# A change to a kernel

A Trainium2 kernel in Tile. Each change is traced through the code before it is run; then its result is given, and at the end why.

## The inputs

From the reference program:

~~~python
D_MODEL = 1024
BATCH = 1
SEQ = 1024
DEPTH = 1
CHUNK = 64
CONV_CH = D_MODEL // 2
CONV_WIDTH = 31
RET_HEADS = 8
RET_DV = (D_MODEL // 2) // RET_HEADS
RET_DK = RET_DV // 2
D_MIX = CONV_CH + RET_HEADS * RET_DV
N_MEM = 256
XATTN_HEADS = 4
XATTN_HEAD_DIM = D_MODEL // XATTN_HEADS
D_FF = 4 * D_MODEL
ROPE_BASE = 10000.0
EPS = 1e-6
IN_SPLITS = (CONV_CH, CONV_CH, RET_HEADS * RET_DK, RET_HEADS * RET_DK, RET_HEADS * RET_DV, RET_HEADS * RET_DV)
D_IN = sum(IN_SPLITS)
GRID_W = 64
CTX_LEN = 256
N_HEADS = 8
N_KV_HEADS = 2
HEAD_DIM = 64
GQA_GROUP = N_HEADS // N_KV_HEADS
ATT_WIDTH = N_HEADS * HEAD_DIM
KV_WIDTH = N_KV_HEADS * HEAD_DIM
CONV_WIDTH_2 = D_MODEL - ATT_WIDTH
CONV_GROUPS = 8
CONV_K = 3
WINDOW = 128
BLOCK = 128
ROPE_THETA = 10000.0
N_EXPERTS = 16
EC_CAPACITY_FACTOR = 2
D_EXPERT = 1024
IN_WIDTH = ATT_WIDTH + 2 * KV_WIDTH + 3 * CONV_WIDTH_2
_drawn_inputs = setup_inputs
def setup_inputs(seed=0):
    out = dict(first_inputs(seed))
    for name, value in second_inputs(seed + 1).items():
        if name != "x":
            out[name + "_2"] = value
    return out
def setup_inputs(seed=0):
    import zlib
    import numpy as np
    out = dict(_drawn_inputs(seed))
    spreads = {}
    factors = {'norm_mix_w': 2.868,
     'conv_b': 3.204,
     'conv_ln_w': 5.297,
     'conv_ln_b': 6.616,
     'ret_gn_w': 6.232,
     'norm_xattn_w': 8.0,
     'norm_mem_w': 8.0,
     'norm_mlp_w': 3.073,
     'ctx_2': 3.867,
     'b_ada_2': 4.615,
     'sink_2': 8.0,
     'g_ffn_2': 3.066}
    for name, (base, spread) in spreads.items():
        noise = np.random.default_rng([zlib.crc32(name.encode()), seed]).standard_normal(out[name].shape)
        drawn = base * np.exp(spread * noise) if base else spread * noise
        out[name] = __import__('jax').numpy.asarray(drawn.astype(out[name].dtype))
    for name, factor in factors.items():
        out[name] = (out[name] * factor).astype(out[name].dtype)
    return out
~~~

## The kernel

This version passes the check below. Parts that the changes do not touch are left out, as marked.

~~~python
import math
from contextlib import ExitStack
import numpy as np
import concourse.bass as bass
import concourse.tile as tile
from concourse import mybir
from concourse._compat import with_exitstack
F32 = mybir.dt.float32
F32R = mybir.dt.float32r
BF = mybir.dt.bfloat16
I32 = mybir.dt.int32
U32 = mybir.dt.uint32
AF = mybir.ActivationFunctionType
OP = mybir.AluOpType
AX = mybir.AxisListType
EPS = 1e-6
MLP_CHUNKS = [2, 2] + [4] * 7
D = 1024
S = 1024
HALF = 512
NEG = -1.0e30
INV_FREQ = [1.0, 0.5623413324356079, 0.3162277638912201, 0.17782793939113617,
# ... lines 23 to 27 left out
def tile_kernel(ctx: ExitStack, tc: tile.TileContext, d, out, stop=None, dbg=None):
    nc = tc.nc
    pe, act, dve, pool = nc.tensor, nc.scalar, nc.vector, nc.gpsimd
    cst = ctx.enter_context(tc.tile_pool(name="cst", bufs=1))
    ty = ctx.enter_context(tc.tile_pool(name="ty", bufs=1))
    sb = ctx.enter_context(tc.tile_pool(name="sb", bufs=1))
    psum = ExitStack()
    ps = [psum.enter_context(tc.tile_pool(name="psA", bufs=1, space=bass.MemoryType.PSUM))]
    def new_psum(name):
        psum.close()
        ps[0] = psum.enter_context(tc.tile_pool(name=name, bufs=1, space=bass.MemoryType.PSUM))
    ctx.callback(psum.close)
    dr = ctx.enter_context(tc.tile_pool(name="dr", bufs=1, space=bass.MemoryType.DRAM))
    cnt = [0]
    def nm(s):
        cnt[0] += 1
        return f"{s}_{cnt[0]}"
    def R(i, shape, dt=F32, name="r"):
        return sb.tile(shape, dt, tag=f"R{i}", bufs=1, name=nm(name))
    def T(i, shape, dt=F32, name="t"):
        return sb.tile(shape, dt, tag=f"T{i}", bufs=1, name=nm(name))
    def B(i, name="b"):
        return ps[0].tile([128, 512], F32, tag=f"B{i}", bufs=1, name=nm(name))
    class Ring:
        def __init__(self, items):
            self.items, self.n = list(items), 0
        def __call__(self):
            self.n += 1
            return self.items[(self.n - 1) % len(self.items)]
    tn = {}
    ty.tile([128, 72], F32, name="pad")
    def tiny(shape, role=None, ring=32):
        n = tn.get(role, 0)
        tn[role] = n + 1
        return ty.tile(shape, F32, tag=f"y{role or ''}{n % ring}", bufs=1, name=nm("y"))
    cst.tile([128, 16], F32, name="pad")
    ident = cst.tile([128, 128], F32, name="ident")
    with tc.high_priority(offset=3900):
        nc.sync.dma_start(ident, d["ident"])
    small = cst.tile([128, 216], F32, name="small")
    with tc.high_priority(offset=3890):
        nc.sync.dma_start(small, d["small"])
    kc = cst.tile([128, 40], F32, name="kc")
# ... lines 71 to 80 left out
    invf = kc[:, 22:38]
    def bcast(t, src, n):
        nc.sync.dma_start(t, bass.AP(tensor=src.tensor, offset=src.offset, ap=[[0, 128], [1, n]]))
        return t
    def bc(i, src, n=1024):
        return bcast(R(i, [128, n], name="bc"), src, n)
    def split(hi, lo, src):
        act.activation(hi, src, AF.Copy)
        dve.tensor_sub(lo, src, hi.bitcast(F32))
    raw_ring = [Ring([("raw", i) for i in range(3)])]
    w_ring = [Ring(range(5))]
    def raw_unit(src):
        pre, i = raw_ring[0]()
        raw = sb.tile([128, 1024], F32, tag=f"{pre}{i}", bufs=1, name=nm("raw"))
        nc.sync.dma_start(raw, src)
        return raw
    def wunits(src, i0, n, ahead=1500):
        res = []
        with tc.high_priority(offset=ahead):
            for u in range(i0, i0 + n):
                raw = raw_unit(src[u])
                w = sb.tile([128, 2, 1024], F32R, tag=f"W{w_ring[0]()}", bufs=1, name=nm("w"))
                split(w[:, 0, :], w[:, 1, :], raw)
                res.append(w)
        return res
    def mm3(out_, l, r, first, last):
        pe.matmul(out_, l[0], r[0], start=first, stop=False)
        pe.matmul(out_, l[0], r[1], start=False, stop=False)
        pe.matmul(out_, l[1], r[0], start=False, stop=last)
    def tm_part(p, lhs, units, k0, first, last):
        n = 2 * len(units)
        for k in range(n):
            w = units[k // 2]
            o = (k % 2) * 512
            mm3(p, lhs(k0 + k), (w[:, 0, o:o + 512], w[:, 1, o:o + 512]), first and k == 0, last and k == n - 1)
    def tm_block(p, lhs, units):
        tm_part(p, lhs, units, 0, True, True)
    def fm_block(p, unit, rhs, n=512):
        for k in range(8):
            mm3(p[:, :n], (unit[:, 0, k * 128:(k + 1) * 128], unit[:, 1, k * 128:(k + 1) * 128]),
                rhs(k), k == 0, k == 7)
    def rsqrt_of(ss, scale, n=1, eps=EPS):
        v = tiny([128, n])
        dve.tensor_scalar(v, ss, scale, eps, op0=OP.mult, op1=OP.add)
        s = tiny([128, n])
        act.activation(s, v, AF.Sqrt)
        r = tiny([128, n])
        dve.reciprocal(r, s)
        a = tiny([128, n])
        dve.tensor_mul(a, r, r)
        dve.tensor_mul(a, a, v)
        dve.tensor_scalar(a, a, -0.5, 1.5, op0=OP.mult, op1=OP.add)
        r2 = tiny([128, n])
        dve.tensor_mul(r2, r, a)
        return r2
    junk = cst.tile([128, 1024], BF, name="junk")
    def sumsq(x):
        ss = tiny([128, 1])
        act.activation(junk, x, AF.Square, accum_out=ss)
        return ss
    def row_rstd(x):
        return rsqrt_of(sumsq(x), 1.0 / D)
    def unit_rows(x):
        dve.tensor_scalar(x, x, row_rstd(x), None, op0=OP.mult)
        return x
    junk2 = T(6, [128, 1024], BF, name="junk2")
    def unit_tiles(xs):
        n = len(xs)
        ss = tiny([128, n])
# ... lines 150 to 161 left out
        return xs
    def scaled(dst, x, r, gain):
        dve.scalar_tensor_tensor(dst, x, r, gain, op0=OP.mult, op1=OP.mult)
        return dst
    tmod = Ring([4, 5, 7])
    def evac_split(hi, lo, p, gain=None, shift=None):
        if gain is None:
            act.activation(hi, p, AF.Copy)
# ... lines 170 to 179 left out
    def col(c, k):
        return None if c is None else c[:, k:k + 1]
    def to_fm(xs, regs, banks, name="hT", gain=None, shift=None):
        res = []
        for k, reg in enumerate(regs):
            p = B(banks(), "ptT")
            for j, x in enumerate(xs):
                pe.transpose(p[:, j * 128:(j + 1) * 128], x[:, k * 128:(k + 1) * 128], ident)
            h = R(reg, [128, 2, 512], F32R, name=name)
            evac_split(h[:, 0, :], h[:, 1, :], p, col(gain, k), col(shift, k))
            res.append(h)
        return res
    def fm_pairs(xs, regs, banks, gain, shift=None):
        res = []
        for kp in range(4):
# ... lines 195 to 206 left out
        return res
    def pair_rhs(hP, sl):
        def f(k):
            h = hP[k // 2]
            return (h[:, k % 2, 0, sl], h[:, k % 2, 1, sl])
        return f
    def fm_one(x, regs, banks, parts=(0, 1), res=None, gain=None, shift=None):
        res = {} if res is None else res
        for kp in parts:
# ... lines 216 to 230 left out
        def f(k):
            h = res[k // 4]
            o = (k % 4) * 128
            return (h[:, 0, o:o + 128], h[:, 1, o:o + 128])
        return f, res
    def tile_of(hT, t):
        half, j = divmod(t, 4)
        def f(k):
            h = hT[half][k]
            return (h[:, 0, j * 128:(j + 1) * 128], h[:, 1, j * 128:(j + 1) * 128])
        return f
    def half_of(hT, half):
        def f(k):
            h = hT[half][k]
            return (h[:, 0, :], h[:, 1, :])
        return f
    def rows(t, n=1):
        return slice(t * 128, (t + n) * 128)
    def dbg_store(name, ap, src):
        if dbg is not None and name in dbg:
            nc.gpsimd.dma_start(dbg[name][ap], src)
    def load(t, src):
        nc.sync.dma_start(t, src)
        return t
    def store(dst, t):
        nc.sync.dma_start(dst, t)
    def dram(shape, name, dt=F32):
        return dr.tile(shape, dt, name=name)
    H = {0: list(range(0, 8)), 1: list(range(8, 16))}
# ... lines 260 to 274 left out
    pos_i = cst.tile([128, 8], I32, name="pos_i")
    load(pos_i, d["positions"])
    posf = cst.tile([128, 8], F32, name="posf")
# ... lines 278 to 282 left out
    TWO_PI = 2 * math.pi
# ... lines 284 to 286 left out
    MAGIC = 12582912.0
    def turns(k, a, unit):
        dve.tensor_scalar(k, a, 1.0 / (TWO_PI * unit), MAGIC, op0=OP.mult, op1=OP.add)
        dve.tensor_scalar(k, k, MAGIC, unit, op0=OP.subtract, op1=OP.mult)
    def less(a, k, c):
        dve.scalar_tensor_tensor(a, k, -c, a, op0=OP.mult, op1=OP.add)
# ... lines 293 to 314 left out
        ub, ua = wunits(d["w_in_fm"], 2 * c, 2)
# ... lines 316 to 339 left out
    for t in range(8):
# ... lines 341 to 343 left out
        dst = r2.rearrange("p (g h f) -> p g h f", g=16, h=2)
        pv = p.rearrange("p (g h f) -> p (g h) f", g=16, h=2)
        A = T(4 + 2 * (t % 2), [128, 512], name="rotA")
# ... lines 347 to 351 left out
        A = A.rearrange("p (g h f) -> p g h f", g=16, h=2)
# ... lines 353 to 359 left out
    def v_tile(t):
        p = B(pv_ring(), "v")
        tm_block(p, tile_of(hT, t), uv)
        r2 = T(tr2(), [128, 512], name="vt")
        act.activation(r2, p, AF.Copy)
        store(v_d[t], r2)
    M = load(R(21, [128, 8, 128], name="M"), d["decay"].rearrange("p (h i) -> p h i", h=8))
# ... lines 367 to 370 left out
    def retention(t):
# ... lines 372 to 386 left out
        PT = []
# ... lines 388 to 453 left out
    def rg_tile(t):
        p = B(pv_ring(), "rg")
        tm_block(p, tile_of(hT, t), ug)
        r2 = T(tr2(), [128, 512], name="rg")
        act.activation(r2, p, AF.Silu)
        store(qr_d[t][:, 1, :], r2)
    for t in range(4):
        rg_tile(t)
# ... lines 462 to 466 left out
    H = {0: [0, 1, 2, 3, 8, 9, 10, 11], 1: [4, 5, 6, 7, 12, 13, 14, 15]}
    ptl = Ring([6, 7])
    zr = Ring([0, 1, 2, 3])
    def merged_ret(half):
        yr = [R(17 + 2 * half + i, [128, 2, 512], name="yr") for i in range(2)]
        for j in range(4):
            load(yr[j // 2][:, j % 2, :], yr_d[half * 4 + j])
        return to_fm([yr[j // 2][:, j % 2, :] for j in range(4)], H[half][:4], ptl, name="mT", gain=g_ret)
    def merged_conv(half):
        hs = slice(half * HALF, (half + 1) * HALF)
        yh = [R(17 + i, [128, 2, 512], name="yh") for i in range(2)]
        for c in range(4):
            load(yh[c // 2][:, c % 2, :], y_d[c][:, hs])
        zs = []
        for j in range(4):
            p = B(ptl(), "yc")
            for c in range(4):
                pe.transpose(p[:, c * 128:(c + 1) * 128], yh[c // 2][:, c % 2, rows(j)], ident)
            st = tiny([128, 6])
            mv = tiny([128, 2])
            dve.bn_stats(st, p)
            dve.bn_aggr(mv, st)
            r = rsqrt_of(mv[:, 1:2], 1.0)
            z = R(zr(), [128, 512], name="z")
            dve.tensor_scalar(z, p, mv[:, 0:1], r, op0=OP.subtract, op1=OP.mult)
            zs.append(z)
        con = []
        for c in range(4):
            p = B(ptl(), "ptz")
            for j in range(4):
                pe.transpose(p[:, rows(j)], zs[j][:, rows(c)], ident)
            f = R(19 + c % 2, [128, 512], name="zsl")
            act.activation(f, p, AF.Silu, scale=col(ln_w, c), bias=col(ln_b, c))
            m = R(H[half][4 + c], [128, 2, 512], F32R, name="mT")
            split(m[:, 0, :], m[:, 1, :], f)
            con.append(m)
        return con
    con = [merged_conv(half) for half in range(2)]
# ... lines 505 to 507 left out
    for h in range(4):
        uni = wunits(d["xk_fm"], 2 * h, 2)
        p = B(pmem(), "km")
        for b in range(2):
            fm_block(p[:, b * 256:(b + 1) * 256], uni[b], pair_rhs(memT, slice(0, 256)), n=256)
        kt = R(24 + h, [128, 2, 512], F32R, name="Kt")
        evac_split(kt[:, 0, :], kt[:, 1, :], p)
        Kt.append(kt)
    for nb in range(2):
        uni = wunits(d["xv_tm"], 4 * nb, 4)
        for j in range(2):
            p = B(pmem(), "vm")
# ... lines 520 to 522 left out
            Vt[j, nb] = vt
    ret.append(merged_ret(1))
    mT = {half: con[half] + ret[half] for half in range(2)}
    hxT = Ring([4, 5, 6, 7])
    def add_out(src, units_src, act_T, tiles, dst_d, name, hxr):
        for nb in range(2):
            uni = wunits(units_src, 4 * nb, 4)
            cs = slice(nb * 512, (nb + 1) * 512)
            for t in tiles:
                x = load(hxr(), src[rows(t), cs])
                p = B(pm(), "wo")
                tm_block(p, tile_of(act_T, t), uni)
                dve.tensor_add(x, p, x)
                store(dst_d[rows(t), cs], x)
                dbg_store(name, (rows(t), cs), x)
    def hx_place():
        return T(hxT(), [128, 512], name="hx")
    def normed(src, half, g, regs, hregs, name):
        xs = []
        for j in range(4):
            x = load(R(regs[j], [128, 1024], name="hin"), src[rows(half * 4 + j), :])
            xs.append(unit_rows(x))
        return to_fm(xs, hregs, pt, name=name, gain=g)
    h1_d = dram([1024, 1024], "h1_d")
    h2_d = dram([1024, 1024], "h2_d")
    HIN = [17, 18, 19, 20]
# ... lines 549 to 553 left out
    def xattn(half):
        oT = []
        for h in range(4):
            uni = wunits(d["xq_fm"], 2 * h, 2)
            qT = []
            for b in range(2):
# ... lines 560 to 562 left out
                evac_split(q[:, 0, :], q[:, 1, :], p)
                qT.append(q)
            Ps = []
            for jp in range(2):
                p = B(pt(), "sc")
                for jj in range(2):
                    js = rows(2 * jp + jj)
                    for b in range(2):
                        ks = slice(b * 256, (b + 1) * 256)
                        mm3(p[:, jj * 256:(jj + 1) * 256], (qT[b][:, 0, js], qT[b][:, 1, js]),
                            (Kt[h][:, 0, ks], Kt[h][:, 1, ks]), b == 0, b == 1)
                mx = tiny([128, 2])
                p3 = p.rearrange("p (j m) -> p j m", j=2)
                dve.tensor_reduce(mx, p3, axis=AX.X, op=OP.max)
                nmx = tiny([128, 2])
                dve.tensor_scalar(nmx, mx, -1.0 / 16, None, op0=OP.mult)
                P = T(Pring(), [128, 2, 256], name="P")
                sm = tiny([128, 2])
                for jj in range(2):
                    act.activation(P[:, jj, :], p3[:, jj, :], AF.Exp, bias=nmx[:, jj:jj + 1], scale=1.0 / 16,
                                   accum_out=sm[:, jj:jj + 1])
                rs = tiny([128, 2])
                dve.reciprocal(rs, sm)
                for jj in range(2):
                    dve.tensor_scalar(P[:, jj, :], P[:, jj, :], rs[:, jj:jj + 1], None, op0=OP.mult)
                    Ps.append(P[:, jj, :])
            PT = []
            for m in range(2):
                p = B(pt(), "PT")
                for j in range(4):
                    pe.transpose(p[:, rows(j)], Ps[j][:, rows(m)], ident)
                pr = R([21, 23][m], [128, 2, 512], F32R, name="PT")
                evac_split(pr[:, 0, :], pr[:, 1, :], p)
                PT.append(pr)
            for b in range(2):
                p = B(pm(), "o")
# ... lines 599 to 604 left out
                evac_split(o[:, 0, :], o[:, 1, :], p)
                oT.append(o)
        return {half: oT}
    oT = xattn(0)
# ... lines 609 to 614 left out
    hm[1] = normed(h2_d, 1, g_mlp, HIN, H[1], "hm")
    acc = [load(R(24 + t, [128, 1024], name="acc"), h2_d[rows(t), :]) for t in range(8)]
    mod_d = dram([4, 1024], "mod_d")
    mws = T(8, [128, 512], name="mws")
    mjunk = mws[:, 0:256].bitcast(BF)
    mpart = mws[:, 256:384].rearrange("p (h n) -> p h n", h=2)
    crow = {}
# ... lines 622 to 626 left out
    def mod_blocks(b0, n):
        for b in range(b0, b0 + n):
            raw = load(R(32, [128, 1024], name="wada"), d["w_ada"][b])
            for o in range(2 if b < 16 else 1):
                for h in range(2):
                    dve.tensor_tensor_reduce(out=mjunk, in0=raw[:, h * 512:(h + 1) * 512], in1=crow[o, h],
                                             op0=OP.mult, op1=OP.add, scale=1.0, scalar=0.0,
                                             accum_out=mpart[:, h, 48 * o + b:48 * o + b + 1])
    rr = Ring([0, 1])
    rv = Ring([2, 3])
    UT = {0: [16, 21, 22, 23], 1: [17, 18, 19, 20]}
    ch0 = 0
    for ch, fbs in enumerate(MLP_CHUNKS):
        uT = {0: [], 1: []}
        for fb in range(fbs):
            uni = wunits(d["up_fm"], ch0 + fb, 1)
            for half in range(2):
                p = B(pm(), "up")
# ... lines 645 to 651 left out
                dve.tensor_sub(ut[:, 1, :], v, ut[:, 0, :].bitcast(F32))
                uT[half].append(ut)
        nu = fbs // 2
        if ch < 8:
            order = [(nb, t) for nb in range(2) for t in range(8)]
        else:
            order = [(nb, t) for t in range(8) for nb in range(2)]
        uni = {}
        for nb, t in order:
            if nb not in uni:
                uni[nb] = wunits(d["down_tm"], ch0 + nb * nu, nu)
            sl = slice(nb * 512, (nb + 1) * 512)
            p = B(pm(), "dn")
            tm_block(p, tile_of(uT, t), uni[nb])
            dve.tensor_add(acc[t][:, sl], p, acc[t][:, sl])
        ch0 += fbs
        if 1 <= ch < 7:
            mod_blocks(8 * ch - 8, 8)
    def row_bc(i, r):
        return bc(i, mod_d[r - 2:r - 1, :])
    def gain_of(i, src, r, tmp):
        a = row_bc(i, r)
        g = bc(tmp, src)
        dve.scalar_tensor_tensor(a, a, 1.0, g, op0=OP.add, op1=OP.mult)
        return a
    wf = bc(32, d["norm_f_w"])
    modT = cst.tile([128, 64], F32, name="modT")
    bcol = load(T(5, [128, 64], name="bcol"), d["b_col"])
    dve.tensor_add(modT, mpart[:, 0, :], mpart[:, 1, :])
    dve.tensor_add(modT, modT, bcol)
    a1, ca1, a2c = (cst.tile([128, 8], F32, name=n) for n in ("a1", "ca1", "a2c"))
    for a, o, g in ((a1, 8, g_mix), (ca1, 56, g_mix), (a2c, 32, g_ffn)):
        dve.scalar_tensor_tensor(a, modT[:, o:o + 8], 1.0, g, op0=OP.add, op1=OP.mult)
    sh1, csh, sh2c = modT[:, 0:8], modT[:, 48:56], modT[:, 24:32]
    p = B(pt(), "modT")
    pe.transpose(p[:32, 0:128], modT[:, 16:48], ident)
    mrow = T(6, [32, 128], name="mrow")
    act.activation(mrow, p[:32, 0:128], AF.Copy)
    store(mod_d.rearrange("r (k p) -> (r k) p", k=8), mrow)
    x2_d = dram([1024, 1024], "x2_d")
    hT2 = {}
    Z = [4, 5, 6, 7, 16, 17, 18, 19]
    zs = []
    for t in range(8):
# ... lines 696 to 699 left out
        s2 = sumsq(x)
        r = rsqrt_of(s1, 1.0 / D)
        q2 = tiny([128, 1])
        dve.tensor_mul(q2, r, r)
        dve.tensor_mul(q2, q2, s2)
        r2 = rsqrt_of(q2, 1.0 / D)
        r3 = tiny([128, 1])
        dve.tensor_mul(r3, r, r2)
        z = R(Z[t], [128, 1024], name="z")
        dve.tensor_scalar(z, x, r3, None, op0=OP.mult)
        act.activation(x, x, AF.Copy, scale=r)
        store(x2_d[rows(t), :], x)
        zs.append(z)
    cx = [unit_rows(load(R(12 + j, [128, 1024], name="ctx"), d["ctx"][rows(j), :])) for j in range(2)]
    hT2[0] = to_fm(zs[:4], H[0], pt, name="hT2", gain=a1, shift=sh1)
    rope = load(T(8, [128, 2, 8, 32], name="rope"), d["rope"].rearrange("p (c t f) -> p c t f", c=2, t=8))
    def rotate(dst, p, nh, t):
        pv = p.rearrange("p (g f) -> p g f", f=32)
        A = T(2, [128, nh * 64], name="rA")
# ... lines 719 to 723 left out
        A = A.rearrange("p (h x f) -> p h x f", h=nh, x=2)
        Bt = Bt.rearrange("p (h x f) -> p h x f", h=nh, x=2)
        dv = dst.rearrange("p (h x f) -> p h x f", h=nh, x=2)
        dve.tensor_sub(dv[:, :, 0, :], A[:, :, 0, :], Bt[:, :, 1, :])
        dve.tensor_add(dv[:, :, 1, :], Bt[:, :, 0, :], A[:, :, 1, :])
    kvn = [0]
    def kv_tile(lhs, uni, t, kdst, vdst):
# ... lines 731 to 738 left out
        if t is not None:
            rotate(kr, p[:, 0:128], 2, t)
        else:
            act.activation(kr, p[:, 0:128], AF.Copy)
        kd = wk.rearrange("p (h l i e) -> p h l i e", h=2, l=2, i=2)
        kr3 = kr.rearrange("p (h e) -> p h e", h=2)
        for i in range(2):
            act.activation(kd[:, :, 0, i, :], kr3, AF.Copy)
            dve.tensor_sub(kd[:, :, 1, i, :], kr3, kd[:, :, 0, 0, :].bitcast(F32))
        pp = B(pt(), "kT")
        for i in range(4):
            pe.transpose(pp[:, rows(i)], wk[:, rows(i)].bitcast(F32), ident)
        for i in range(4):
            act.activation(kdst[i], pp[:, rows(i)], AF.Copy)
        v2 = vdst.rearrange("p (h l e) -> p h l e", h=2, l=2)
        pv = p[:, 128:256].rearrange("p (h e) -> p h e", h=2)
        with tc.high_priority(offset=100):
            evac_split(v2[:, :, 0, :], v2[:, :, 1, :], pv)
    K2 = [R(24 + i, [128, 1024], F32R, name="K2") for i in range(4)]
# ... lines 758 to 760 left out
    def kv_latent(t, uni):
        kv_tile(tile_of(hT2, t), uni, t, [K2[i][:, rows(t)] for i in range(4)], V2[1 + t // 4][:, t % 4, :])
    def q_tile(t, uni):
        p = B(pm(), "q2")
        tm_block(p, tile_of(hT2, t), uni)
        qr = T(t % 2, [128, 512], name="qr")
        rotate(qr, p, 8, t)
        store(q_d[t], qr)
    ukv = wunits(d["w_in2_kv"], 0, 2)
    for t in range(4):
        kv_latent(t, ukv)
    for t in range(2):
        hcT = fm_one(cx[t], [14, 15], pt, gain=ca1, shift=csh)[0]
        kv_tile(hcT, ukv, None, [K2c[:, i, rows(t)] for i in range(4)], V2[0][:, t, :])
    hT2[1] = to_fm(zs[4:], H[1], pt, name="hT2", gain=a1, shift=sh1)
    uq = wunits(d["w_in2_q"], 0, 4)
    for t in range(8):
        q_tile(t, uq)
    ukv = wunits(d["w_in2_kv"], 0, 2)
    for t in range(4, 8):
        kv_latent(t, ukv)
    sink8 = cst.tile([128, 8], F32, name="sink8")
    bcast(sink8, d["sink"], 8)
    nsink = cst.tile([128, 8], F32, name="nsink")
    dve.tensor_scalar(nsink, sink8, -1.0, None, op0=OP.mult)
    wmr = T(7, [128, 512], F32R, name="wmr")
    wm = load(T(8, [128, 512], name="wm"), d["wmask"])
    act.activation(wmr, wm, AF.Copy)
    identr = wmr[:, 384:512]
    at_d = [dram([512, 512], f"at_{h}") for h in range(2)]
    new_psum("psB")
    PO = Ring([5])
    PTB = Ring([6, 7])
    pT = Ring([(0, 1), (2, 3)])
    w_ring[0] = Ring(range(4))
    PW = sb.tile([128, 3, 640], F32, tag="W4", bufs=1, name="PW")
    def p_place(kv, i):
        if kv == 0:
            return R(28 + i, [128, 640], name="P2")
        return R(18, [128, 640], name="P2") if i == 3 else PW[:, i, :]
    def attention(t):
        qt = load(T(6, [128, 512], name="qt"), q_d[t])
        qT = R([19, 32][t % 2], [128, 4, 2, 128], F32R, name="qT2")
        p = B(PTB(), "q2T")
        for i in range(4):
            pe.transpose(p[:, rows(i)], qt[:, rows(i)], ident)
        p4 = p.rearrange("p (h i) -> p h i", h=4)
        for r in range(2):
            src = p4[64 * r:64 * r + 64, :, :]
            act.activation(qT[0:64, :, r, :], src, AF.Copy)
            dve.tensor_sub(qT[64:128, :, r, :], src, qT[0:64, :, r, :].bitcast(F32))
        qT = qT.rearrange("p h r i -> p (h r) i")
        lo, hi = max(t - 1, 0), min(t + 1, 7)
        nl = (hi - lo + 1) * 128
        m0 = 0 if t > 0 else 128
        for kv in range(2):
            Pl = []
            for hp in range(2):
                sm = tiny([128, 4, 2])
                nmx = tiny([128, 2])
                h0 = 4 * kv + 2 * hp
                for jj in range(2):
                    h = h0 + jj
                    s2 = ps[0].tile([128, 1024], F32, tag=f"D{jj}", bufs=1, name=nm("s2"))
                    pc, pl, sc = s2[:, 256:512], s2[:, 512:512 + nl], s2[:, 256:512 + nl]
                    pe.matmul(pl, identr, wmr[:, m0:m0 + nl], start=True, stop=False)
                    for l in range(2):
                        pe.matmul(pl, qT[:, h, :], K2[2 * kv + l][:, lo * 128:lo * 128 + nl],
                                  start=False, stop=(l == 1))
                    for l in range(2):
                        pe.matmul(pc, qT[:, h, :], K2c[:, 2 * kv + l, :], start=(l == 0), stop=(l == 1))
                    mx = tiny([128, 1])
                    with tc.high_priority(offset=1000):
                        dve.tensor_reduce(mx, sc, axis=AX.X, op=OP.max)
                        dve.scalar_tensor_tensor(nmx[:, jj:jj + 1], mx, -0.125, nsink[:, h:h + 1], op0=OP.mult, op1=OP.min)
                    P = p_place(kv, 2 * hp + jj)
                    act.activation(P[:, :256 + nl], sc, AF.Exp, bias=nmx[:, jj:jj + 1], scale=0.125,
                                   accum_out=sm[:, 0, jj:jj + 1])
                    Pl.append(P)
                dve.tensor_add(sm[:, 2, :], sink8[:, h0:h0 + 2], nmx)
                act.activation(sm[:, 1, :], sm[:, 2, :], AF.Exp)
                rs = tiny([128, 2])
                dve.tensor_add(rs, sm[:, 0, :], sm[:, 1, :])
                dve.reciprocal(rs, rs)
                for jj in range(2):
                    P = Pl[2 * hp + jj]
                    dve.tensor_scalar(P[:, :256 + nl], P[:, :256 + nl], rs[:, jj:jj + 1], None, op0=OP.mult)
            nkb = 2 + (hi - lo + 1)
            po = B(PO(), "o2")
            for kb in range(nkb):
                p = B(PTB(), "P2T")
                for i in range(4):
                    pe.transpose(p[:, rows(i)], Pl[i][:, rows(kb)], ident)
                i0, i1 = pT()
                ph, pl_ = T(i0, [128, 512], F32R, name="P2h"), T(i1, [128, 512], F32R, name="P2l")
                evac_split(ph, pl_, p)
                vt = kb if kb < 2 else 4 + lo + kb - 2
                vv = V2[vt // 4][:, vt % 4, kv * 128:(kv + 1) * 128]
                last = kb == nkb - 1
# ... lines 860 to 864 left out
            cor = T(4, [128, 512], name="cor")
            act.activation(cor[64:128, :], po[64:128, :], AF.Copy)
            att = T(5, [128, 512], name="att")
            dve.tensor_add(att[0:64, :], po[0:64, :], cor[64:128, :])
            ao = at_d[t // 4][kv * 256:(kv + 1) * 256, rows(t % 4)].rearrange("(h e) i -> e h i", h=4)
            store(ao, att[0:64, :].rearrange("p (h i) -> p h i", h=4))
    for t in range(8):
        attention(t)
    c_d = {}
    pmc = Ring([0])
    for c in range(4):
        uni = wunits(d["w_in2_fm"], 3 * c, 3)
        uc = R(16, [128, 1024], name="u2")
        yc = R(17, [128, 1024], name="y2")
        for half in range(2):
            sl = slice(half * HALF, (half + 1) * HALF)
            g = T(8, [128, 512], name="cg")
            p = B(pmc(), "cg")
            fm_block(p, uni[0], half_of(hT2, half))
            with tc.high_priority(offset=2000):
                act.activation(g, p, AF.Copy)
            p = B(pmc(), "hv")
            fm_block(p, uni[1], half_of(hT2, half))
            with tc.high_priority(offset=2000):
                dve.tensor_mul(uc[:, sl], p, g)
        with tc.high_priority(offset=2000):
            dve.tensor_scalar(yc, uc, convw2[:, c, 1:2], None, op0=OP.mult)
            dve.scalar_tensor_tensor(yc[:, 1:], uc[:, :1023], convw2[:, c, 0:1], yc[:, 1:], op0=OP.mult, op1=OP.add)
            dve.scalar_tensor_tensor(yc[:, :1023], uc[:, 1:], convw2[:, c, 2:3], yc[:, :1023], op0=OP.mult, op1=OP.add)
        c_d[c] = dram([128, 1024], f"c_{c}")
        for half in range(2):
            sl = slice(half * HALF, (half + 1) * HALF)
            p = B(pmc(), "bg")
            fm_block(p, uni[2], half_of(hT2, half))
            with tc.high_priority(offset=2000):
                dve.tensor_mul(yc[:, sl], p, yc[:, sl])
            store(c_d[c][:, sl], yc[:, sl])
    w_ring[0] = Ring(range(5))
    new_psum("psC")
    gt1 = row_bc(16, 2)
    a2 = gain_of(17, d["g_ffn"], 4, 32)
    sh2 = row_bc(32, 3)
    x3_d = dram([1024, 1024], "x3_d")
    hf_d = dram([1024, 1024], "hf_d")
    wr = T(8, [128, 8, 16], name="wr")
    aff = T(7, [128, 4, 48], name="aff")
    dve.memset(aff, 0.0)
    load(wr, d["w_router"].rearrange("p (k e) -> p k e", k=8))
    p = B(7, "lb")
    for k in range(8):
        pe.matmul(p[:, :16], sh2c[:, k:k + 1].to_broadcast([128, 128]), wr[:, k, :], start=(k == 0), stop=(k == 7))
    lbias = cst.tile([128, 16], F32, name="lbias")
    act.activation(lbias, p[:, :16], AF.Copy)
    dve.tensor_mul(wr, wr, a2c[:, :, None].to_broadcast([128, 8, 16]))
    pw = Ring([0, 1, 2, 3])
    pr_ = Ring([4, 5, 6])
    mfr = Ring([18, 19, 20, 21])
    gtr = Ring([0, 1, 2, 3])
    fTr = Ring([22, 23])
    def mixed(half):
        m2 = []
        for kp in range(4):
            f = R(mfr(), [128, 2, 512], name="mf")
            for i in range(2):
                k = 2 * kp + i
                load(f[:, i, :], at_d[half][rows(k), :] if k < 4 else c_d[k - 4][:, half * 512:(half + 1) * 512])
            for i in range(2):
                m = R(H[half][2 * kp + i], [128, 2, 512], F32R, name="m2")
                split(m[:, 0, :], m[:, 1, :], f[:, i, :])
                m2.append(m)
        m2 = {half: m2}
        hx = [load(R(24 + 4 * half + j, [128, 1024], name="x2"), x2_d[rows(half * 4 + j), :]) for j in range(4)]
        af = aff[:, :, 32 * half:32 * half + 16]
        for nb in range(2):
            uni = wunits(d["w_out2_tm"], 4 * nb, 4)
            for j in range(4):
                t = half * 4 + j
                x = hx[j]
                p = B(pw(), "wo2")
                tm_block(p, tile_of(m2, t), uni)
                sl = slice(nb * 512, (nb + 1) * 512)
                g = T(gtr(), [128, 512], name="gated")
                dve.tensor_mul(g, p, gt1[:, sl])
                dve.tensor_add(x[:, sl], g, x[:, sl])
                if nb == 0:
                    continue
                fT = R(fTr(), [128, 8, 128], name="x3T")
                for b in range(2):
                    p = B(pr_(), "x3T")
                    for i in range(4):
                        pe.transpose(p[:, rows(i)], x[:, rows(4 * b + i)], ident)
                    act.activation(fT[:, 4 * b:4 * b + 4, :].rearrange("p k i -> p (k i)"), p, AF.Copy)
                pl = B(pr_(), "lg")
                for k in range(8):
                    pe.matmul(pl[:, :16], fT[:, k, :], wr[:, k, :], start=(k == 0), stop=(k == 7))
                r = row_rstd(x)
                dve.scalar_tensor_tensor(af[:, j, :], pl[:, :16], r, lbias, op0=OP.mult, op1=OP.add)
                store(x3_d[rows(t), :], x)
                dbg_store("x3", (rows(t), slice(0, 1024)), x)
                scaled(x, x, r, a2)
                dve.tensor_add(x, x, sh2)
                store(hf_d[rows(t), :], x)
        mx = tiny([128, 4])
        dve.tensor_reduce(mx, af, axis=AX.X, op=OP.max)
        dve.tensor_sub(af, af, mx[:, :, None].to_broadcast([128, 4, 16]))
        act.activation(af, af, AF.Exp)
        sm = tiny([128, 4])
        dve.tensor_reduce(sm, af, axis=AX.X, op=OP.add)
        dve.reciprocal(sm, sm)
        dve.tensor_mul(af, af, sm[:, :, None].to_broadcast([128, 4, 16]))
    mixed(0)
    mixed(1)
    anti = T(6, [128, 128], name="anti")
    load(anti, d["anti"])
    aT = T(4, [48, 512], name="aT")
    p = B(7, "aT")
    for j in range(4):
        pe.transpose(p[:48, rows(j)], aff[:, j, :], ident)
    act.activation(aT, p[:48, :], AF.Copy)
    top = T(5, [48, 3, 128], name="top")
    G, Iu, If = top[:, 0, :], top[:, 1, :].bitcast(U32), top[:, 2, :]
    for r in range(16):
        sl = slice(8 * r, 8 * r + 8)
        dve.max(G[:, sl], aT)
        dve.max_index(Iu[:, sl], G[:, sl], aT)
        if r < 15:
            dve.match_replace(out=aT, in_to_replace=G[:, sl], in_values=aT, imm_value=-1.0)
    dve.tensor_scalar(If, Iu, kc[:48, 38:39], None, op0=OP.add)
    p = B(4, "GT")
    pe.transpose(p[:, 0:48], G, ident[:48, :48])
    pe.transpose(p[:, 48:96], If, ident[:48, :48])
    gi = T(0, [128, 2, 3, 16], name="gi")
    dve.tensor_copy(gi.rearrange("p a h e -> p (a h e)"), p[:, :96])
    A = gi[:, :, 0, :]
    p = B(5, "rev")
    pe.matmul(p[:, :96], anti, gi.rearrange("p a h e -> p (a h e)"), start=True, stop=True)
    bd = T(1, [128, 2, 3, 16], name="bd")
    dve.tensor_copy(bd.rearrange("p a h e -> p (a h e)"), p[:, :96])
    bv = bd[:, :, 2, :]
    GT = cst.tile([128, 16], F32, name="GT")
    IT = cst.tile([128, 16], U32, name="IT")
    pick = T(2, [128, 2, 16], name="pick")
    dve.tensor_sub(pick[:, 1, :], A[:, 1, :], bv[:, 1, :])
    dve.tensor_tensor(pick[:, 0, :], A[:, 0, :], bv[:, 0, :], op=OP.is_ge)
    dve.tensor_mul(pick[:, 1, :], pick[:, 1, :], pick[:, 0, :])
    dve.tensor_add(IT, pick[:, 1, :], bv[:, 1, :])
    dve.tensor_max(GT, A[:, 0, :], bv[:, 0, :])
    raw_ring[0] = Ring([("R", i) for i in H[0] + [24, 25, 26, 27, 18, 19, 20, 21]]
                       + [("raw", i) for i in range(3)] + [("R", i) for i in H[1] + [32]])
    PTB = Ring([6, 7])
    gt2 = row_bc(16, 5)
    pga = Ring([0, 1, 2, 3])
    sar = Ring([0, 1])
    xT = {}
    def gather(e):
        xs = R(28, [128, 1024], name="xs")
        nc.gpsimd.indirect_dma_start(out=xs, out_offset=None, in_=hf_d,
                                     in_offset=bass.IndirectOffsetOnAxis(ap=IT[:, e:e + 1], axis=0))
        xT[e] = fm_one(xs, [29, 30], PTB)[0]
    gather(0)
    for e in range(16):
        hh = R(31, [128, 1024], name="hh")
        hreg = [22, 23]
        hT_, hres = None, {}
        for nb in range(2):
            sl = slice(nb * 512, (nb + 1) * 512)
            ua = wunits(d["experts"], e * 24 + nb * 8, 4, 1500 if e + nb else 1)
            p = B(pga(), "ga")
            tm_block(p, xT[e], ua)
            sa = T(sar(), [128, 512], name="sa")
            act.activation(sa, p, AF.Silu)
            uu = wunits(d["experts"], e * 24 + nb * 8 + 4, 4)
            p = B(pga(), "up")
            tm_block(p, xT[e], uu)
            dve.tensor_mul(hh[:, sl], p, sa)
            hT_, hres = fm_one(hh, hreg, PTB, parts=(nb,), res=hres)
        if e < 15:
            gather(e + 1)
        yy = R(17, [128, 1024], name="yy")
        pd = [B(4 + nb, "dn") for nb in range(2)]
        for kp in range(2):
            for nb in range(2):
                ud = wunits(d["experts"], e * 24 + 16 + kp * 4 + nb * 2, 2)
                tm_part(pd[nb], hT_, ud, 4 * kp, kp == 0, kp == 1)
        for nb in range(2):
            sl = slice(nb * 512, (nb + 1) * 512)
            dve.scalar_tensor_tensor(yy[:, sl], pd[nb], GT[:, e:e + 1], gt2[:, sl], op0=OP.mult, op1=OP.mult)
        if e < 15:
            nc.gpsimd.indirect_dma_start(out=x3_d, out_offset=bass.IndirectOffsetOnAxis(ap=IT[:, e:e + 1], axis=0),
                                         in_=yy, in_offset=None, compute_op=OP.add)
    gf = bc(28, d["g_final"])
    sq = tiny([128, 1])
    act.activation(sq, sa[:, 0:1], AF.Square)
    act.activation(sq, sq, AF.Sqrt)
    xl = R(29, [128, 1024], name="xl")
    nc.gpsimd.indirect_dma_start(out=xl, out_offset=None, in_=x3_d,
                                 in_offset=bass.IndirectOffsetOnAxis(ap=IT[:, 15:16], axis=0))
    xs = [raw_unit(x3_d[rows(t), :]) for t in range(8)]
    for t4 in (0, 4):
        ss = tiny([128, 4])
        for t in range(t4, t4 + 4):
            act.activation(junk, xs[t], AF.Square, accum_out=ss[:, t - t4:t - t4 + 1])
        r = rsqrt_of(ss, 1.0 / D, 4)
        for t in range(t4, t4 + 4):
            scaled(xs[t], xs[t], r[:, t - t4:t - t4 + 1], gf)
            store(out[rows(t), :], xs[t])
    with tc.high_priority(offset=1500):
        ss = tiny([128, 2])
        for nb in range(2):
            sl = slice(nb * 512, (nb + 1) * 512)
            dve.tensor_add(xl[:, sl], xl[:, sl], yy[:, sl])
            act.activation(junk[:, sl], xl[:, sl], AF.Square, accum_out=ss[:, nb:nb + 1])
        st = tiny([128, 1])
        dve.tensor_add(st, ss[:, 0:1], ss[:, 1:2])
        scaled(xl, xl, rsqrt_of(st, 1.0 / D), gf)
    nc.gpsimd.indirect_dma_start(out=out, out_offset=bass.IndirectOffsetOnAxis(ap=IT[:, 15:16], axis=0),
                                 in_=xl, in_offset=None)
def _tm(W, cols):
    K = W.shape[0]
    res = []
    for c0 in cols:
        b = W[:, c0:c0 + 512].reshape(K // 256, 2, 128, 512)
        res.append(np.transpose(b, (0, 2, 1, 3)).reshape(K // 256, 128, 1024))
    return np.ascontiguousarray(np.concatenate(res, 0))
def _fm(W, cols):
    res = []
    for c0 in cols:
        b = W[:, c0:c0 + 128].reshape(-1, 8, 128, 128)
        res.append(np.transpose(b, (0, 2, 1, 3)).reshape(-1, 128, 1024))
    return np.ascontiguousarray(np.concatenate(res, 0))
def _colp(v):
    return np.ascontiguousarray(v.reshape(-1, 128).T)
def _constants():
    h = np.arange(8, dtype=np.float64)
    lg = np.log1p(-np.exp2(-5.0 - h))
    p = np.arange(128)
    kc = np.zeros((128, 40), np.float32)
    sc = 32.0 ** -0.5
    kc[:, 0:8] = np.exp(lg[None, :] * (127 - p)[:, None])
    kc[:, 8:16] = np.exp(lg[None, :] * (p + 1)[:, None]) * sc
    for b in range(2):
        kc[:, 16 + b] = np.exp(lg[4 * b + p // 32] * 128)
    for hh in range(4):
        kc[:, 18 + hh] = (p // 32 == hh)
    kc[:, 38] = 512.0 * (p >= 32)
    kc[:, 22:38] = np.array(INV_FREQ, np.float32)[None, :]
    j = p[:, None]
    i = p[None, :]
    same = (j // 64) == (i // 64)
    M = np.zeros((128, 8, 128), np.float64)
    for hh in range(8):
        M[:, hh, :] = np.where(same, np.exp(lg[hh] * np.abs(i - j)), np.where(j < i, np.exp(lg[hh] * np.maximum(i - j, 0)), 0.0)) * sc
    row = np.repeat(np.arange(16), 64).astype(np.float32)
    col = np.tile(np.arange(64), 16).astype(np.float32)
# ... lines 1119 to 1125 left out
    wm[:, 384:512] = np.eye(128)
    return {"ident": np.eye(128, dtype=np.float32), "iota": np.arange(1024, dtype=np.float32), "anti": np.ascontiguousarray(np.eye(128, dtype=np.float32)[::-1]), "kconst": kc, "rope": rope, "wmask": wm,
            "decay": M.reshape(128, 1024).astype(np.float32)}
def layout(inputs):
# ... lines 1130 to 1136 left out
    small[:, 128:140] = np.transpose(f["conv_w_2"].reshape(3, 4, 128), (2, 1, 0)).reshape(128, 12)
    for i, n in enumerate(("norm_mix_w", "norm_xattn_w", "norm_mlp_w", "norm_mem_w")):
        small[:, 156 + 8 * i:164 + 8 * i] = _colp(f[n])
    small[:, 188:196] = _colp(f["g_mix_2"][0])
    small[:, 196:204] = _colp(f["g_ffn_2"][0])
    for i, n in enumerate(("ret_gn_w", "conv_ln_w", "conv_ln_b")):
        small[:, 204 + 4 * i:208 + 4 * i] = _colp(f[n])
    a["small"] = small
# ... lines 1145 to 1153 left out
    W = f["w_in"]
# ... lines 1155 to 1164 left out
    for fbs in MLP_CHUNKS:
        chunks.append(_tm(dn[r0:r0 + fbs * 128], [0, 512]))
        r0 += fbs * 128
    a["down_tm"] = np.concatenate(chunks, 0)
    a["w_ada"] = np.ascontiguousarray(f["w_ada_2"][0].T.reshape(48, 128, 1024))
    W = f["w_in_2"][0]
# ... lines 1171 to 1178 left out
    for e in range(16):
        for nb in (0, 512):
            ex += [_tm(wg[e], [nb]), _tm(wu[e], [nb])]
        for kp in (0, 512):
            ex += [_tm(wd[e][kp:kp + 512], [0, 512])]
    a["experts"] = np.concatenate(ex, 0)
    return a
def build(shapes, stop=None, dbg=None):
    import concourse.bacc as bacc
    nc = bacc.Bacc("TRN2", target_bir_lowering=False, num_devices=1)
    d = {n: nc.dram_tensor(n, s, dt, kind="ExternalInput").ap() for n, (s, dt) in shapes.items()}
    out = nc.dram_tensor("out_0_dram", (S, D), F32, kind="ExternalOutput").ap()
    dd = {n: nc.dram_tensor(n, s, F32, kind="ExternalOutput").ap() for n, s in (dbg or {}).items()}
    with tile.TileContext(nc) as tc:
        tile_kernel(tc, d, out, stop=stop, dbg=dd)
    return nc
def kernel(**inputs):
    from concourse.bass_utils import run_bass_kernel_spmd as _run
    arrays = layout(inputs)
    nc = build({n: (v.shape, mybir.dt.from_np(v.dtype)) for n, v in arrays.items()})
    r = _run(nc, [arrays], core_ids=[0])
    return r.results[0]["out_0_dram"].reshape(1, S, D)
~~~

## The check

Each version is built for the chip and then run in the instruction-level simulator with its race detector on. The run must end, and the outputs must be finite and agree with the reference within bounds. A version can fail by a data race, a semaphore race, a deadlock, NaN or inf, wrong values, a read of memory that it has not written, or a refusal by the build. The simulator fills memory that was never written with NaN and refuses most reads of bytes that still belong to an earlier tile. Tile gives a tile its slot at its first write; tiles of one tag take their slots in the order in which the code first writes them, while other ready work may be reordered; a deadlock over slots is found when the kernel is built.

## Change 1, to the kernel above

~~~diff
--- before.py
+++ after.py
@@ -921,6 +921,10 @@
     mfr = Ring([18, 19, 20, 21])
     gtr = Ring([0, 1, 2, 3])
     fTr = Ring([22, 23])
+    last_row = []
+    junk3 = T(6, [128, 1024], BF, name="junk3")
+    def scaled_ins(dst, x, r, gain):
+        return dve.scalar_tensor_tensor(dst, x, r, gain, op0=OP.mult, op1=OP.mult)
     def mixed(half):
         m2 = []
         for kp in range(4):
@@ -957,13 +961,24 @@
                 pl = B(pr_(), "lg")
                 for k in range(8):
                     pe.matmul(pl[:, :16], fT[:, k, :], wr[:, k, :], start=(k == 0), stop=(k == 7))
-                r = row_rstd(x)
-                dve.scalar_tensor_tensor(af[:, j, :], pl[:, :16], r, lbias, op0=OP.mult, op1=OP.add)
+                if t < 7:
+                    r = row_rstd(x)
+                else:
+                    ss = tiny([128, 1])
+                    dve.tensor_tensor_reduce(out=junk3, in0=x, in1=x, op0=OP.mult, op1=OP.add, scale=1.0,
+                                             scalar=0.0, accum_out=ss)
+                    r = rsqrt_of(ss, 1.0 / D)
                 store(x3_d[rows(t), :], x)
                 dbg_store("x3", (rows(t), slice(0, 1024)), x)
-                scaled(x, x, r, a2)
-                dve.tensor_add(x, x, sh2)
-                store(hf_d[rows(t), :], x)
+                hrow = x if t < 7 else R(18, [128, 1024], name="hrow")
+                i1 = scaled_ins(hrow, x, r, a2)
+                i2 = dve.scalar_tensor_tensor(af[:, j, :], pl[:, :16], r, lbias, op0=OP.mult, op1=OP.add)
+                if t == 7:
+                    tc.keep_in_program_order(i2)
+                    last_row.append(hrow)
+                    continue
+                dve.tensor_add(hrow, hrow, sh2)
+                store(hf_d[rows(t), :], hrow)
         mx = tiny([128, 4])
         dve.tensor_reduce(mx, af, axis=AX.X, op=OP.max)
         dve.tensor_sub(af, af, mx[:, :, None].to_broadcast([128, 4, 16]))
@@ -974,41 +989,43 @@
         dve.tensor_mul(af, af, sm[:, :, None].to_broadcast([128, 4, 16]))
     mixed(0)
     mixed(1)
-    anti = T(6, [128, 128], name="anti")
-    load(anti, d["anti"])
-    aT = T(4, [48, 512], name="aT")
     p = B(7, "aT")
     for j in range(4):
         pe.transpose(p[:48, rows(j)], aff[:, j, :], ident)
-    act.activation(aT, p[:48, :], AF.Copy)
-    top = T(5, [48, 3, 128], name="top")
+    hrow = last_row[0]
+    i1 = dve.tensor_add(hrow, hrow, sh2)
+    store(hf_d[rows(7), :], hrow)
+    aT = T(4, [48, 512], name="aT")
+    top = T(5, [48, 4, 128], name="top")
     G, Iu, If = top[:, 0, :], top[:, 1, :].bitcast(U32), top[:, 2, :]
+    src = p[:48, :]
     for r in range(16):
         sl = slice(8 * r, 8 * r + 8)
-        dve.max(G[:, sl], aT)
-        dve.max_index(Iu[:, sl], G[:, sl], aT)
+        i1 = dve.max(G[:, sl], src)
+        if r == 0:
+            tc.keep_in_program_order(i1)
+        dve.max_index(Iu[:, sl], G[:, sl], src)
         if r < 15:
-            dve.match_replace(out=aT, in_to_replace=G[:, sl], in_values=aT, imm_value=-1.0)
-    dve.tensor_scalar(If, Iu, kc[:48, 38:39], None, op0=OP.add)
+            dve.match_replace(out=aT, in_to_replace=G[:, sl], in_values=src, imm_value=-1.0)
+            src = aT
+    Gr = top[32:48, 3, :]
+    act.activation(Gr, G[32:48, ::-1], AF.Copy)
+    dve.tensor_copy(If[0:16, :], Iu[0:16, :])
+    dve.tensor_scalar(If[32:48, :], Iu[32:48, ::-1], 512.0, None, op0=OP.add)
+    gi = T(0, [128, 4, 16], name="gi")
     p = B(4, "GT")
-    pe.transpose(p[:, 0:48], G, ident[:48, :48])
-    pe.transpose(p[:, 48:96], If, ident[:48, :48])
-    gi = T(0, [128, 2, 3, 16], name="gi")
-    dve.tensor_copy(gi.rearrange("p a h e -> p (a h e)"), p[:, :96])
-    A = gi[:, :, 0, :]
-    p = B(5, "rev")
-    pe.matmul(p[:, :96], anti, gi.rearrange("p a h e -> p (a h e)"), start=True, stop=True)
-    bd = T(1, [128, 2, 3, 16], name="bd")
-    dve.tensor_copy(bd.rearrange("p a h e -> p (a h e)"), p[:, :96])
-    bv = bd[:, :, 2, :]
+    for i, (v, b) in enumerate(((G, 0), (If, 0), (top[:, 3, :], 32), (If, 32))):
+        pe.transpose(p[:, 16 * i:16 * i + 16], v[b:b + 16, :], ident[b:b + 16, b:b + 16])
+    dve.tensor_copy(gi.rearrange("p a e -> p (a e)"), p[:, 0:64])
+    av, ai, bv, bi = (gi[:, i, :] for i in range(4))
     GT = cst.tile([128, 16], F32, name="GT")
     IT = cst.tile([128, 16], U32, name="IT")
     pick = T(2, [128, 2, 16], name="pick")
-    dve.tensor_sub(pick[:, 1, :], A[:, 1, :], bv[:, 1, :])
-    dve.tensor_tensor(pick[:, 0, :], A[:, 0, :], bv[:, 0, :], op=OP.is_ge)
+    dve.tensor_sub(pick[:, 1, :], ai, bi)
+    dve.tensor_tensor(pick[:, 0, :], av, bv, op=OP.is_ge)
     dve.tensor_mul(pick[:, 1, :], pick[:, 1, :], pick[:, 0, :])
-    dve.tensor_add(IT, pick[:, 1, :], bv[:, 1, :])
-    dve.tensor_max(GT, A[:, 0, :], bv[:, 0, :])
+    it_ins = dve.tensor_add(IT, pick[:, 1, :], bi)
+    dve.tensor_max(GT, av, bv)
     raw_ring[0] = Ring([("R", i) for i in H[0] + [24, 25, 26, 27, 18, 19, 20, 21]]
                        + [("raw", i) for i in range(3)] + [("R", i) for i in H[1] + [32]])
     PTB = Ring([6, 7])
@@ -1028,7 +1045,11 @@
         hT_, hres = None, {}
         for nb in range(2):
             sl = slice(nb * 512, (nb + 1) * 512)
-            ua = wunits(d["experts"], e * 24 + nb * 8, 4, 1500 if e + nb else 1)
+            if e + nb:
+                ua = wunits(d["experts"], e * 24 + nb * 8, 4)
+            else:
+                with tc.issue_after(it_ins.ins):
+                    ua = wunits(d["experts"], 0, 4)
             p = B(pga(), "ga")
             tm_block(p, xT[e], ua)
             sa = T(sar(), [128, 512], name="sa")
~~~

### Trace

1. The diff, hunk by hunk.
- Hunk 1: new tile `junk3` on tag T6, [128,1024] bf16; list `last_row`; helper `scaled_ins`.
- Hunk 2: for t = 7 the sum of squares moves to VectorE `tensor_tensor_reduce` into `junk3`; `hrow` goes to tag R18; its add and store are deferred; the logit write `i2` moves after the scaling.
- Hunk 3: `anti` and the reversing matmul in B5 go; round 0 of the top-k reads PSUM B7; `top` (T5) grows to [48,4,128]; reversed copies on partitions 32 to 47; four 16-row transposes into B4; `gi` (T0) becomes [128,4,16].
- Hunk 4: the first four expert units are issued under `tc.issue_after(it_ins.ins)`, with `ahead` 1500 instead of 1.

2. Tag T6. Does `junk3` block another tile? It is declared before `mixed`, but the slot comes at the first write, at t = 7. The last printed tile on T6 before it is `qt` of attention, read by transposes that need nothing from `mixed`. `anti` was the next user and is removed. The size, 2048 bytes a partition, equals that of `junk2 = T(6, [128, 1024], BF)`. No cycle forms.

3. The row path for t < 7. `hrow` is `x`, so `scaled_ins` overwrites x after `store(x3_d[rows(t), :], x)`, ordered by the tile dependency. `i2` reads `pl`, `r` and `lbias`, never x, so the swap leaves the logits unchanged. The reduce at t = 7 has both inputs at partition 0 and the same argument form as in `mod_blocks`; `accum_out=ss` is fp32.

4. Tag R18. `mfr` cycles 18, 19, 20, 21, four calls per half, so R18 holds `mf` at kp = 0 of half 1. Its readers are the two `split` calls, upstream of every matmul of that half. `hrow` takes R18 after them; 4096 bytes in both cases. The deferred `dve.tensor_add(hrow, hrow, sh2)` reads `sh2` on R32, whose next tile comes from the later raw ring. In that ring R18 is entry 12, filled by the thirteenth raw unit, which waits for the store of `hrow`. That store needs only VectorE work written earlier. `gather(0)` reads `hf_d` after the store in program order, on the same DRAM tile.

5. The top-k loop. B7 is written by four transposes: `p[:48, 0:512]`, all columns. Round 0: `max`, `max_index` and `match_replace` read `src = p[:48, :]`; each names one PSUM operand, `G` and `aT` are in SBUF. `match_replace` writes all of `aT`, which is its first write, and `src = aT` from round 1. Round 15 fills `G[:, 120:128]` without a replace. The next B7 tile, from `PTB` in `fm_one`, waits for these readers. Rows 16 to 31 come from the zeroed columns of `aff`, finite as before.

6. The index lists. `G` and `Iu` cover 48 rows × 128 columns. `If[0:16]` is a converted copy of indices below 512, exact in fp32. `If[32:48]` is reversed plus 512.0, which matches `kc[:, 38] = 512.0 * (p >= 32)`. `Gr` writes `top[32:48, 3, :]`. Rows 16 to 31 of `If` and rows 0 to 31 of plane 3 are never written, and the transposes read only `If[0:16]`, `If[32:48]`, `G[0:16]` and `top[32:48, 3]`. `top` is 2048 bytes, equal to `att` on T5. Whether the builder takes a `::-1` slice cannot be traced here; the Trainium skill's SBUF page records a backward step on VectorE only.

7. The merge values. After a transpose, `av[k, e]` is the k-th largest of half 0, `bv[k, e]` the (127−k)-th of half 1. The elementwise maximum gives the top 128 of 256, as `anti` arranged before. `IT = (ai − bi)·ge + bi` picks the matching index. The arithmetic is sound.

8. The four transposes into B4, by hand.
- i = 0: input partitions 0 to 15, output `p[:, 0:16]`.
- i = 1: partitions 0 to 15, output columns 16 to 31.
- i = 2: b = 32, partitions 32 to 47, `ident[32:48, 32:48]`, columns 32 to 47.
- i = 3: partitions 32 to 47, columns 48 to 63.
All four write all 128 partitions of the one tile `p = B(4, "GT")`, a single 2 KiB bank. The old code read both inputs from partition 0 with `ident[:48, :48]`, one row position. The Trainium skill, TensorE page, says the row of the tile position follows the start partition of the SBUF operands, and that matmuls on distinct row groups run concurrently, starting a few nanoseconds apart. So i = 1 sits at row tile 0 and i = 2 at row tile 32.

9. What orders i = 1 against i = 2? They write disjoint columns and read different planes, so no data dependency joins them, and the loop holds no wait or other engine's instruction between them. Two TensorE instructions get queue order only. Matmuls start and end in program order, but that does not stop their writes from overlapping in time. The Trainium skill, PSUM page, states that different row tiles cannot access the same bank at once, that software must synchronise them, and that two such writes into one bank × quadrant raise the collision error. i = 2 waits for `Gr` from ScalarE and i = 1 for the VectorE copy into `If[0:16]`; neither wait implies that the other transpose has finished. The pair is an unordered bank conflict in all four quadrants of B4.

10. Hunk 4. The units wait in queue order behind `it_ins` on VectorE only. `it_ins` depends on `gi`, not on any W slot or raw slot, so the added edge closes no cycle. The W tags they take were last read by the `w_out2_tm` matmuls, upstream of the router. `keep_in_program_order` only pins `i2` and the first `max` behind earlier code, none of which waits on them.

11. Weighing. Slots, unwritten bytes and values close in steps 2 to 7 and 10. A refusal at build, over the reversed slice or the new helper calls, would come first but is not shown by any printed line. The conflict of step 9 is present in the instruction stream on every schedule, since no semaphore stands between the row-0 and row-32 transposes. The forecast is a PSUM bank conflict on B4, reported as a data race.

Verdict before the run: it fails with a data race (chance of passing: 22 in 100).

### Result

The version failed with a data race.

~~~text
PsumBankConflict: PSUM bank conflict (core 0): PE WRITE(GT_2804_15677) and the earlier PE WRITE(GT_2804_15677) both use PSUM bank 5, partitions 0-31, and nothing orders them: the earlier instruction is PE instruction #8731 and engine PE is only synchronized with PE instructions through #8729. PSUM collision: two Tensor Engine matmuls from different row tiles (stationary operands at SBUF partitions 0 and 32, tiling mode 32x128) write the same PSUM bank quadrant (partitions 0-127 and 0-127) without ordering. The PE array runs different row tiles of one tiling mode concurrently; on trn2 this is NRT error 1004 (PSUM_COLLISION) at 4 or more fp32 columns per matmul and silently wrong sums at 1-2 columns.
Prior Instruction I-15679 :  PE Matmult wait:S[DVE_49]>=2411 out=[dt.float32@GT_2804_15677_set+16:[[512, 128], [1, 16]]] in=[dt.float32@ident_71_set:[[128, 16], [1, 16]], dt.float32@top_2802_15625_set+256:[[512, 16], [1, 128]]] start_tensor_calc=True stop_tensor_calc=True is_transpose=True tile_size=(32, 128) tile_position=(0, 0)  update:S[PE_49]++1
Current Instruction I-15680 :  PE Matmult wait:S[Activation_49]>=1082 out=[dt.float32@GT_2804_15677_set+32:[[512, 128], [1, 16]]] in=[dt.float32@ident_71_set+4128:[[128, 16], [1, 16]], dt.float32@top_2802_15625_set+16768:[[512, 16], [1, 128]]] start_tensor_calc=True stop_tensor_calc=True is_transpose=True tile_size=(32, 128) tile_position=(32, 0)  update:S[PE_49]++1
~~~

## Trying a fix

Step 9 found it: the message's prior instruction I-15679 is transpose i = 1 at tile_position (0, 0), and the current I-15680 is i = 2 at (32, 0), both in `B(4, "GT")`, bank 5. The repair must give each row tile its own bank; B5 was freed with "rev".

~~~diff
--- before.py
+++ after.py
@@ -1014,8 +1014,9 @@
     dve.tensor_scalar(If[32:48, :], Iu[32:48, ::-1], 512.0, None, op0=OP.add)
     gi = T(0, [128, 4, 16], name="gi")
-    p = B(4, "GT")
-    for i, (v, b) in enumerate(((G, 0), (If, 0), (top[:, 3, :], 32), (If, 32))):
-        pe.transpose(p[:, 16 * i:16 * i + 16], v[b:b + 16, :], ident[b:b + 16, b:b + 16])
-    dve.tensor_copy(gi.rearrange("p a e -> p (a e)"), p[:, 0:64])
+    for s, (b, vals) in enumerate(((0, G), (32, top[:, 3, :]))):
+        p = B(4 + s, "GT")
+        for i, v in enumerate((vals, If)):
+            pe.transpose(p[:, 16 * i:16 * i + 16], v[b:b + 16, :], ident[b:b + 16, b:b + 16])
+        dve.tensor_copy(gi[:, 2 * s:2 * s + 2, :].rearrange("p a e -> p (a e)"), p[:, 0:32])
     av, ai, bv, bi = (gi[:, i, :] for i in range(4))
     GT = cst.tile([128, 16], F32, name="GT")
~~~

Row tile 0 now writes only B4 and row tile 32 only B5, so their overlap touches two banks. Each pair shares one row tile and ends in its own copy, which fills `gi` planes 0 to 1 or 2 to 3. No PSUM tag is added, and the later `pd` tiles wait for both copies. One VectorE copy is added. What remains is a later fault that the stopped run could not show; the merge order agrees with the old one, so passing is likely. Chance of passing: 88 in 100.

The patched version passed the check.

The run confirms the diagnosis and the separate banks; the patched version was not run on a chip. The patch cures the fault and keeps the whole change, at the price of a second bank and one more VectorE copy. The try's "must give each row tile its own bank" is too strong: a common start partition or a wait would also do. No other printed place has the slip. Hunks 1, 2 and 4 were not tested alone.

## Why change 1 failed

Two TensorE writes from different row tiles of one tiling mode must not meet in one PSUM bank × quadrant, even at disjoint columns; software must synchronise them. Step 9 and the message agree on this. Before the change, both transposes started at partition 0, so they shared one row position. A chip would be harmed too: at 16 fp32 columns an overlap raises error 1004, as the message says (not run on a chip).

The trace in hindsight. Steps 8 and 9 decided it, and both hold.

Step 4 has two false phrases. The store of `hrow` does not need "only VectorE work written earlier": the scaling reads `r`, whose `Sqrt` runs on ScalarE, and the add reads `sh2`, which a DMA loads; all of it is written earlier, so the conclusion stands. The other is that the two `split` calls are "upstream of every matmul of that half". The k = 0 matmuls read only `m2[0]`, so the second `split` is upstream from k = 1 on. Every finished `tm_block` needs both, so `hrow` still gets R18.

Step 5 rested on left-out lines of `fm_one` for the next B7 tile. The doubts of steps 6 and 11 are settled: the build took the `::-1` slices, `keep_in_program_order` and `issue_after`. The patched version passed, so no second fault that the check can see was hidden behind the first.

To carry over. When a change adds transposes or matmuls whose SBUF operands are partition slices, list each operand's start partition and each output's PSUM tile. Two from different row tiles of one tiling mode into one bank × quadrant need a common start partition, separate PSUM tiles, or a wait or an explicit drain between them.
